# Last expert pass: the previous pass's scatter deferred into the up-projection banks, with the buffers, waits and order around it rearranged

A Trainium2 kernel in raw Bass, reviewed for correctness before it was run.

## The reference

~~~python
import math
import jax, jax.numpy as jnp
from jax import lax
import numpy as np
D_MODEL = 1024
BATCH = 1
SEQ = 256
DEPTH = 1
POOL_WIDTH = D_MODEL // 2
POOL_WINDOWS = (2, 4, 8, 16)
N_POOL_GROUPS = 4
POOL_GROUP = POOL_WIDTH // N_POOL_GROUPS
HEAD_DIM = 64
N_Q_HEADS = (D_MODEL // 2) // HEAD_DIM
N_KV_HEADS = N_Q_HEADS // 4
Q_PER_KV = N_Q_HEADS // N_KV_HEADS
ATTN_WIDTH = N_Q_HEADS * HEAD_DIM
KV_WIDTH = N_KV_HEADS * HEAD_DIM
WINDOW = 128
BLOCK = 128
N_BUCKETS = 32
MAX_DISTANCE = 128
N_EXPERTS = 32
TOP_K = 4
D_FF = D_MODEL
SWIGLU_LIMIT = 7.0
SWIGLU_ALPHA = 1.702
RMS_EPS = 1e-5
IN_WIDTH = POOL_WIDTH + ATTN_WIDTH + 2 * KV_WIDTH + 2 * D_MODEL
SPLITS = (POOL_WIDTH,
          POOL_WIDTH + ATTN_WIDTH,
          POOL_WIDTH + ATTN_WIDTH + KV_WIDTH,
          POOL_WIDTH + ATTN_WIDTH + 2 * KV_WIDTH,
          POOL_WIDTH + ATTN_WIDTH + 2 * KV_WIDTH + D_MODEL)
kernel_name = "hybrid_pool_swa_sink_moe"
def rmsnorm(x, g):
    xf = x.astype(jnp.float32)
    y = xf * lax.rsqrt(jnp.mean(xf * xf, axis=-1, keepdims=True) + RMS_EPS)
    return (y * g.astype(jnp.float32)).astype(x.dtype)
def t5_bucket(dist):
    max_exact = N_BUCKETS // 2
    d = np.maximum(dist, 1).astype(np.float32)
    large = max_exact + (np.log(d / max_exact) / math.log(MAX_DISTANCE / max_exact)
                         * (N_BUCKETS - max_exact)).astype(np.int32)
    large = np.minimum(large, N_BUCKETS - 1)
    return np.where(dist < max_exact, dist, large).astype(np.int32)
def multiscale_pool(u, pool_w, pool_scale):
    B, S, _ = u.shape
    ug = u.reshape(B, S, N_POOL_GROUPS, POOL_GROUP).astype(jnp.float32)
    cs = jnp.cumsum(ug, axis=1)
    cs0 = jnp.pad(cs, ((0, 0), (1, 0), (0, 0), (0, 0)))
    pos = jnp.arange(1, S + 1, dtype=jnp.float32)
    means = []
    for g, w in enumerate(POOL_WINDOWS):
        lo = jnp.pad(cs0[:, :S + 1 - w, g], ((0, 0), (w - 1, 0), (0, 0)))
        cnt = jnp.minimum(pos, float(w))[None, :, None]
        means.append((cs[:, :, g] - lo) / cnt)
    z = (jnp.stack(means, axis=2) - ug).astype(u.dtype)
    z = jnp.einsum('bsgc,gcd->bsgd', z, pool_w)
    return z.reshape(B, S, POOL_WIDTH) * pool_scale
def sliding_window_attention(q, k, v, sinks, rel_bias):
    B, S, _ = q.shape
    nb = S // BLOCK
    qb = q.reshape(B, nb, BLOCK, N_KV_HEADS, Q_PER_KV, HEAD_DIM)
    k4 = k.reshape(B, S, N_KV_HEADS, HEAD_DIM)
    v4 = v.reshape(B, S, N_KV_HEADS, HEAD_DIM)
    pad = ((0, 0), (BLOCK, 0), (0, 0), (0, 0))
    kp, vp = jnp.pad(k4, pad), jnp.pad(v4, pad)
    blk = (B, nb, BLOCK, N_KV_HEADS, HEAD_DIM)
    kb = jnp.concatenate([kp[:, :S].reshape(blk), k4.reshape(blk)], axis=2)
    vb = jnp.concatenate([vp[:, :S].reshape(blk), v4.reshape(blk)], axis=2)
    qi = np.arange(BLOCK)[:, None]
    kj = np.arange(2 * BLOCK)[None, :]
    dist = BLOCK + qi - kj
    in_band = (dist >= 0) & (dist < WINDOW)
    bucket = t5_bucket(np.clip(dist, 0, None))
    bias = jnp.transpose(rel_bias[bucket].astype(jnp.float32), (2, 0, 1))
    bias = bias.reshape(N_KV_HEADS, Q_PER_KV, BLOCK, 2 * BLOCK)
    kpos = (np.arange(nb)[:, None, None] - 1) * BLOCK + kj[None]
    mask = in_band[None] & (kpos >= 0)
    scores = jnp.einsum('bnqhgd,bnkhd->bnhgqk', qb, kb,
                        preferred_element_type=jnp.float32) * (HEAD_DIM ** -0.5)
    scores = jnp.where(mask[None, :, None, None], scores + bias[None, None], -1e30)
    sink = jnp.broadcast_to(sinks.astype(jnp.float32).reshape(1, 1, N_KV_HEADS, Q_PER_KV, 1, 1),
                            scores.shape[:-1] + (1,))
    probs = jax.nn.softmax(jnp.concatenate([scores, sink], axis=-1), axis=-1)[..., :-1]
    out = jnp.einsum('bnhgqk,bnkhd->bnqhgd', probs.astype(v.dtype), vb)
    return out.reshape(B, S, ATTN_WIDTH)
def clamped_swiglu(hu):
    glu, lin = hu[..., ::2], hu[..., 1::2]
    glu = jnp.minimum(glu, SWIGLU_LIMIT)
    lin = jnp.clip(lin, -SWIGLU_LIMIT, SWIGLU_LIMIT)
    return glu * jax.nn.sigmoid(SWIGLU_ALPHA * glu) * (lin + 1.0)
def moe(h, w_router, b_router, w_up, b_up, w_down, b_down):
    B, S, D = h.shape
    t = h.reshape(-1, D)
    logits = (t @ w_router + b_router).astype(jnp.float32)
    top_vals, top_idx = lax.top_k(logits, TOP_K)
    top_w = jax.nn.softmax(top_vals, axis=-1)
    gates = jnp.einsum('tk,tke->te', top_w, jax.nn.one_hot(top_idx, N_EXPERTS, dtype=jnp.float32))
    out = jnp.zeros((t.shape[0], D), jnp.float32)
    for e in range(N_EXPERTS):
        act = clamped_swiglu(t @ w_up[e] + b_up[e])
        out = out + gates[:, e:e + 1] * (act @ w_down[e] + b_down[e]).astype(jnp.float32)
    return out.astype(h.dtype).reshape(B, S, D)
def setup_inputs(seed: int = 0) -> dict:
    key = jax.random.key(seed)
    ks = jax.random.split(key, 20)
    f32 = jnp.float32
    n = lambda k, shape, s: jax.random.normal(k, shape, f32) * s
    return {
        "x": n(ks[0], (BATCH, SEQ, D_MODEL), 1.0),
        "norm1_g": 1.0 + n(ks[1], (DEPTH, D_MODEL), 0.02),
        "w_in": n(ks[2], (DEPTH, D_MODEL, IN_WIDTH), D_MODEL ** -0.5),
        "pool_w": n(ks[3], (DEPTH, N_POOL_GROUPS, POOL_GROUP, POOL_GROUP), POOL_GROUP ** -0.5),
        "pool_scale": 1.0 + n(ks[4], (DEPTH, POOL_WIDTH), 0.02),
        "w_pool_proj": n(ks[5], (DEPTH, POOL_WIDTH, D_MODEL), POOL_WIDTH ** -0.5),
        "sinks": n(ks[6], (DEPTH, N_Q_HEADS), 1.0),
        "w_attn_proj": n(ks[7], (DEPTH, ATTN_WIDTH, D_MODEL), ATTN_WIDTH ** -0.5),
        "w_out": n(ks[8], (DEPTH, D_MODEL, D_MODEL), D_MODEL ** -0.5),
        "norm2_g": 1.0 + n(ks[9], (DEPTH, D_MODEL), 0.02),
        "w_router": n(ks[10], (DEPTH, D_MODEL, N_EXPERTS), D_MODEL ** -0.5),
        "b_router": n(ks[11], (DEPTH, N_EXPERTS), 0.01),
        "w_up": n(ks[12], (DEPTH, N_EXPERTS, D_MODEL, 2 * D_FF), D_MODEL ** -0.5),
        "b_up": n(ks[13], (DEPTH, N_EXPERTS, 2 * D_FF), 0.01),
        "w_down": n(ks[14], (DEPTH, N_EXPERTS, D_FF, D_MODEL), D_FF ** -0.5),
        "b_down": n(ks[15], (DEPTH, N_EXPERTS, D_MODEL), 0.01),
        "rel_bias": n(ks[16], (N_BUCKETS, N_Q_HEADS), 0.5),
        "final_g": 1.0 + n(ks[17], (D_MODEL,), 0.02),
    }
def reference(x, norm1_g, w_in, pool_w, pool_scale, w_pool_proj, sinks, w_attn_proj, w_out,
              norm2_g, w_router, b_router, w_up, b_up, w_down, b_down, rel_bias, final_g):
    for l in range(DEPTH):
        h = rmsnorm(x, norm1_g[l])
        u, q, k, v, g_pool, g_attn = jnp.split(h @ w_in[l], SPLITS, axis=-1)
        y_pool = multiscale_pool(u, pool_w[l], pool_scale[l]) @ w_pool_proj[l]
        y_attn = sliding_window_attention(q, k, v, sinks[l], rel_bias) @ w_attn_proj[l]
        mixed = jax.nn.sigmoid(g_pool) * y_pool + jax.nn.sigmoid(g_attn) * y_attn
        x = x + mixed @ w_out[l]
        x = x + moe(rmsnorm(x, norm2_g[l]), w_router[l], b_router[l], w_up[l], b_up[l],
                    w_down[l], b_down[l])
    return rmsnorm(x, final_g)
_drawn_inputs = setup_inputs
def setup_inputs(seed=0):
    import zlib
    import numpy as np
    out = dict(_drawn_inputs(seed))
    spreads = {}
    factors = {'sinks': 2.829, 'b_up': 8.0, 'b_down': 8.0, 'final_g': 2.871}
    for name, (base, spread) in spreads.items():
        noise = np.random.default_rng([zlib.crc32(name.encode()), seed]).standard_normal(out[name].shape)
        drawn = base * np.exp(spread * noise) if base else spread * noise
        out[name] = __import__('jax').numpy.asarray(drawn.astype(out[name].dtype))
    for name, factor in factors.items():
        out[name] = (out[name] * factor).astype(out[name].dtype)
    return out
~~~

## The kernel before

This version passed the check below.

Parts that the change does not touch are left out, as marked.

~~~python
import math
from contextlib import ExitStack
import numpy as np
import concourse.bass as bass
from concourse import mybir
F32 = mybir.dt.float32
I32 = mybir.dt.int32
ALU = mybir.AluOpType
ACT = mybir.ActivationFunctionType
AX = mybir.AxisListType
P = 128
D = 1024
SEQ = 256
TT = SEQ // P
KD = D // P
POOL_WIDTH = 512
POOL_WINDOWS = (2, 4, 8, 16)
NG = len(POOL_WINDOWS)
PAD = max(POOL_WINDOWS)
HEADS, KV_HEADS, HD = 8, 2, 64
ATTN_WIDTH = HEADS * HD
KW = ATTN_WIDTH // P
WINDOW = 128
N_BUCKETS, MAX_DISTANCE = 32, 128
MASKED = -1e30
E, TOP_K = 32, 4
LIMIT, ALPHA, EPS = 7.0, 1.702, 1e-5
SLOTS = P // 2
PASSES = E // 2
ROUNDS = SEQ // SLOTS - 1
LISTED = 16
NJ, CH = 4, 512
CF = CH // 2
UNRANKED = 1024.0
R = 10
SLOT = KD * CH
LANDED = 16
BIAS_PASS = 2
C_U, C_KV, C_Q, C_GP, W_POOL, C_GPA, W_ATTN, C_GA, C_GA2, W_OUT0, W_OUT1 = range(11)
MIXER_LOADS = 11
W_IN_LOAD = [C_U, C_Q, C_KV, C_GP, C_GPA, C_GA, C_GA2]
GATE_POOL_AT = POOL_WIDTH + ATTN_WIDTH + 2 * KV_HEADS * HD
GATE_ATTN_AT = GATE_POOL_AT + D
KK, MH = 4, 2
UP_LOADS = 2 * KK
LOADS = UP_LOADS + 2 * MH
EXPERTS_AT = MIXER_LOADS + 1
ALL_LOADS = EXPERTS_AT + PASSES * LOADS
FIRST, LAST = 0, PASSES - 1
IN_PARTS = ([(FIRST, LOADS - 2), (FIRST, LOADS - 1), (FIRST + 1, 0), (FIRST + 1, 1), (FIRST + 1, 2), (FIRST + 1, 3)]
# ... lines 51 to 75 left out
LANDED_AT, LANDED_LOADS = count_landed()
UNITS = ([(f"xT{m}", "act") for m in range(4)]
# ... lines 78 to 88 left out
UNIT = {name: n for n, (name, _) in enumerate(UNITS)}
# ... lines 90 to 103 left out
def hybrid_block_kernel(nc, x, norm1_g, w_in, pool_w, pool_scale, w_pool_proj, sinks, w_attn_proj,
# ... lines 105 to 109 left out
    skew = nc.dram_tensor("skew", [HEADS, 3 * WINDOW], F32, kind="Internal").ap()
    with ExitStack() as ctx:
        def sb(name, shape, dt=F32):
            return ctx.enter_context(nc.sbuf_tensor(name, shape, dt))
        def sem(name):
            return ctx.enter_context(nc.semaphore(name))
        ring = sb("ring", [P, R, SLOT])
        bank = [ctx.enter_context(nc.psum_tensor(f"bank{i}", [P, CH], F32)) for i in range(8)]
# ... lines 118 to 246 left out
        bias_done, bias_added = sem("bias_done"), sem("bias_added")
        y0_copied, y1_copied = sem("y0_copied"), sem("y1_copied")
        ids_ready = sem("ids_ready")
        pick_ready, spread_ready, rows_ready = sem("pick_ready"), sem("spread_ready"), sem("rows_ready")
        gather_done, xg_copied = sem("gather_done"), sem("xg_copied")
        spreadT_done, spreadT_copied = sem("spreadT_done"), sem("spreadT_copied")
        scatter_done = sem("scatter_done")
        added = sem("added")
        scaled_ready, result0_ready, result1_ready = sem("scaled_ready"), sem("result0_ready"), sem("result1_ready")
        def emptied_at(name):
# ... lines 257 to 259 left out
                return x1T_ready, int(name[4:]) + 5
            if name == "squares":
                return std_ready, 2 * TT
            n = UNIT[name]
            by = UNITS[n][1]
            return emptied[by], sum(b == by for _, b in UNITS[:n + 1])
        def load_at(n):
            return full[n % R], LANDED * (n // R + 1)
        up_banks, down_banks, turn_bank, gather_bank = bank[0:4], bank[4:6], bank[6], bank[7]
        def scatter_bank(q, last):
            return bank[(6, 7, 4, 5)[q] if last else (6, 4, 5, 7)[q]]
        def gate_bufs(j, last):
            at = y if j % 2 and last else swi
            return [at[:, n * CF:(n + 1) * CF] for n in range(3)]
        def slot_of(load):
            return (EXPERTS_AT + load) % R
        block = ctx.enter_context(nc.Block())
        @block.sync
        def _(sp):
            def load_w_in(n, c):
                wide = min(CH, w_in_d.shape[1] - c * CH)
                sp.dma_start(ring[:, n % R, 0:KD * wide].rearrange("p (k n) -> p k n", k=KD),
                             w_in_d[:, c * CH:c * CH + wide].rearrange("(k p) n -> p k n", p=P)).then_inc(full[n % R], LANDED)
            def load_rows(n, src):
                sp.dma_start(ring[:, n % R, :].rearrange("p (k n) -> p k n", n=D),
                             src.rearrange("(k p) n -> p k n", p=P)).then_inc(full[n % R], LANDED)
            def load_expert(slot, load, pair):
# ... lines 287 to 303 left out
            def load_half(slot, g, load, h, landed):
# ... lines 305 to 309 left out
                else:
                    m = (load - UP_LOADS) // 2
                    src = w_down_d[2 * g + e:2 * g + e + 1, m * CH:(m + 1) * CH, :].rearrange("e (p k) n -> p (e k n)", p=P)
                sp.dma_start(ring[:, slot, part], src[:, part]).then_inc(landed, 16)
            def load_tail(n):
                src = w_down_d[2 * LAST:2 * LAST + 2, CH:2 * CH, n * CH:(n + 1) * CH].rearrange("e (p k) n -> p e k n", p=P)
# ... lines 316 to 340 left out
            def wait_freed(g, load):
# ... lines 342 to 347 left out
                elif kk == KK - 1:
                    sp.wait_ge(cols_done, NJ * (g + 1))
                else:
                    sp.wait_ge(up_done, (KK - 1) * g + kk + 1)
# ... lines 352 to 413 left out
        def _(pool):
# ... lines 415 to 435 left out
            for step in range(NG):
# ... lines 437 to 441 left out
                nc.gpsimd.tensor_tensor(dst[:, step:NG, PAD:], src[:, step:NG, PAD:],
                                        src[:, step:NG, PAD - far:PAD + SEQ - far], ALU.add).then_inc(summed, 1)
                src = dst
            for t in range(TT):
# ... lines 446 to 449 left out
            for j in range(NJ):
                glu, lin, sig = gate_bufs(j, True)
                pool.wait_ge(gated_ready, LAST * NJ + (j + 1))
                pool.wait_ge(sigmoid_ready, LAST * NJ + (j + 1))
                nc.gpsimd.tensor_tensor(hid[:, j * CF:(j + 1) * CF], lin, sig, ALU.mult).then_inc(hid_ready, 1)
            pool.wait_ge(extra_ready, 1)
            extras = pool.value_load(n_extra[0:1, 0:1], min_val=0, max_val=LISTED)
            pool.wait_ge(fin_loaded, 16)
            for t in range(TT):
                pool.wait_ge(added, (extras + PASSES) * 4 + (t - 3))
                nc.gpsimd.tensor_tensor(result[:, t, 0:CH], acc[:, t, 0:CH], fin_g[:, 0:CH], ALU.mult).then_inc(scaled_ready, 1)
        @block.scalar
        def _(act):
# ... lines 463 to 477 left out
            for m in range(4):
                act.wait_ge(unit_done, UNIT[f"xT{m}"] + 1)
                nc.scalar.copy(xT[:, 2 * m:2 * m + 2, :].rearrange("p k t -> p (k t)"), bank[UNIT[f"xT{m}"] % 8][:, :]).then_inc(emptied["act"], 1)
            act.dma_start(pwt, pool_w[0].rearrange("g c d -> c g d")).then_inc(pw_loaded, 16)
            act.dma_start(snk, sinks[0].partition_broadcast(P)).then_inc(sinks_loaded, 16)
            act.dma_start(w_rt, w_router[0].rearrange("(k p) e -> p k e", p=P)).then_inc(router_loaded, 16)
            act.dma_start(b_rt[:, :], b_router[0].partition_broadcast(P)).then_inc(router_loaded, 16)
            act.dma_start(g2, norm2_g[0].rearrange("(k p) -> p k", p=P), allow_slow_non_contiguous=True).then_inc(g2_loaded, 16)
            act.dma_start(psc, pool_scale[0].rearrange("(k p) -> p k", p=P), allow_slow_non_contiguous=True).then_inc(psc_loaded, 16)
            act.dma_start(g2x[:, :], norm2_g[0].rearrange("(p k) -> p k", p=P)).then_inc(g2x_loaded, 16)
            for i in range(2):
# ... lines 489 to 515 left out
            for i in range(1, 6, 2):
# ... lines 517 to 519 left out
                dst = dst.rearrange("p h k q -> p (h k q)") if i < 4 else dst.rearrange("p h q -> p (h q)")
                nc.scalar.copy(dst, bank[u % 8][:, :]).then_inc(emptied["act"], 1)
            for c in range(KD - 1, 2 * KD):
                gate_sigmoid(c)
            act.wait_ge(unit_done, UNIT[f"gate_attn{KD - 1}"] + 1)
            nc.scalar.copy(x1T[:, KD // 2:KD, :], xT[:, KD // 2:KD, :]).then_inc(xT_moved, 1)
            link(nc.scalar.activation(warm, eps, ACT.Sqrt))
            for c in range(KD):
# ... lines 528 to 536 left out
            for j in range(4):
                t, half = j % 2, j // 2
                act.wait_ge(unit_done, UNIT[f"back{j}"] + 1)
                nc.scalar.activation(x1r[:, t, :].rearrange("p (k c q) -> p k c q", k=KD, c=KD)[:, :, 4 * half:4 * half + 4, :],
                                     bank[UNIT[f"back{j}"] % 8][:, :].rearrange("p (c k q) -> p k c q", c=4, k=KD), ACT.Copy,
                                     scale=rstd[:, t:t + 1]).then_inc(emptied["act"], 1)
            link(nc.scalar.activation(warm, eps, ACT.Exp))
            for j in range(NJ):
                act.dma_start(bdn[j * E:(j + 1) * E, :], b_down[0][:, j * CF:(j + 1) * CF]).then_inc(bdn_loaded, 16)
            act.wait_ge(centred, 1)
            nc.scalar.activation(expd, dist_max, ACT.Exp).then_inc(expd_ready, 1)
            link(nc.scalar.activation(warm, eps, ACT.Sigmoid))
            def copy_spreadT(g):
                act.wait_ge(spreadT_done, g + 1)
                nc.scalar.copy(spreadT, down_banks[0][:, 0:SEQ]).then_inc(spreadT_copied, 1)
            def copy_hidT(g, m):
                act.wait_ge(hidT_done, g * MH + (m + 1))
                nc.scalar.copy(hidT[:, 4 * m:4 * m + 4, :].rearrange("p k s -> p (k s)"), turn_bank[:, :]).then_inc(hidT_copied, 1)
            def act_pass(g, biased=False, last=False):
                copy_spreadT(g)
                if biased:
                    act.wait_ge(gateT_done, 1)
                    nc.scalar.copy(gateT, down_banks[1][:, 0:SEQ]).then_inc(gateT_copied, 1)
                for j in range(NJ):
                    glu, lin, sig = gate_bufs(j, last)
                    act.wait_ge(glu_ready, g * NJ + (j + 1))
                    nc.scalar.activation(sig, glu, ACT.Sigmoid, scale=ALPHA).then_inc(sigmoid_ready, 1)
                for m in range(MH):
                    copy_hidT(g, m)
                act.wait_ge(down0_done, g + 1)
                nc.scalar.copy(y[:, 0:CH], down_banks[0][:, :]).then_inc(y0_copied, 1)
            for g in range(PASSES):
                act_pass(g, biased=(g == BIAS_PASS), last=(g == LAST))
            act.wait_ge(extra_ready, 1)
            extras = act.value_load(n_extra[0:1, 0:1], min_val=0, max_val=LISTED)
# ... lines 572 to 577 left out
            for n in range(2):
                for t in range(TT):
                    act.wait_ge(added, (extras + PASSES) * 4 + (2 * n + t - 3))
                    link(nc.scalar.activation(squares[:, t, n * CH:(n + 1) * CH], acc[:, t, n * CH:(n + 1) * CH], ACT.Square,
                                              accum_out=ss_half[:, t, n:n + 1]))
# ... lines 583 to 596 left out
        def _(pe):
            def begin(name):
# ... lines 599 to 601 left out
                return bank[n % 8]
            def keep_warm(b, n):
                for _ in range(n):
                    nc.tensor.matmul(b[:, 0:P], ident[:, :], ident[:, :], start=True, stop=True)
            pe.wait_ge(consts, 4)
            keep_warm(bank[UNIT["u1"]], 4)
            pe.wait_ge(g1_loaded, 16)
            nc.tensor.matmul(bank[UNIT["u0"]][:, 0:KD], g1_rows, ident[0:KD, 0:KD], start=True, stop=True).then_inc(g1_turned, 1)
            keep_warm(bank[UNIT["u1"]], 4)
            bs = [begin(f"xT{m}") for m in range(4)]
# ... lines 612 to 625 left out
            b = begin("bias_rows")
            nc.tensor.matmul(b[0:HEADS, 0:3 * WINDOW], rel, bmap, start=True, stop=True).then_inc(unit_done, 1)
            def chunk(n, wide=CH):
                return ring[:, n % R, 0:KD * wide].rearrange("p (k n) -> p k n", k=KD)
# ... lines 630 to 669 left out
            for blk, keys, groups in ((1, 2 * WINDOW, ((0, 1, 2, 3), (4, 5, 6, 7))), (0, WINDOW, (tuple(range(8)),))):
                for n, hs in enumerate(groups):
                    bs = [begin(f"scores{blk}_{2 * n + odd}") for odd in range(2)]
                    for at, h in enumerate(hs):
# ... lines 674 to 677 left out
                        if at >= len(hs) - 2:
                            ins.then_inc(unit_done, 1)
            def gated(kind, at, w_load, rhs, channels, rhs_ready):
                for c in channels:
                    n = W_IN_LOAD[(at + c * P) // CH]
# ... lines 683 to 772 left out
            pe.wait_ge(x1sq_ready, KD)
            squares_part(x1sq[1], False).then_inc(unit_done, 2)
            add_logits().then_inc(logits_done, 1)
            turn_back(0, [1, 2, 3]).then_inc(unit_done, 1)
# ... lines 777 to 783 left out
            nc.tensor.matmul(b[:, E:2 * E], ones, chosen[:, 0, :], start=True, stop=False)
            nc.tensor.matmul(b[:, E:2 * E], before, chosen[:, 1, :], start=False, stop=True).then_inc(unit_done, 1)
            b = begin("served")
            nc.tensor.matmul(b[:, 0:E], ones, chosen[:, 0, :], start=True, stop=False)
            nc.tensor.matmul(b[:, 0:E], ones, chosen[:, 1, :], start=False, stop=True).then_inc(unit_done, 1)
            def gather(g, lo, hi, b, done):
                pe.wait_ge(pick_ready, g + 1)
# ... lines 791 to 800 left out
            def turn_gate():
                pe.wait_ge(gate4_ready, 1)
                for t in range(TT):
                    ins = nc.tensor.transpose(down_banks[1][:, t * P:(t + 1) * P], gate4[:, t].rearrange("p j e -> p (j e)"), ident[:, :])
                ins.then_inc(gateT_done, 1)
            def down_bias(t):
                for j in range(NJ):
                    ins = nc.tensor.matmul(bank[4 + j][:, t * CF:(t + 1) * CF], gateT[j * E:(j + 1) * E, t * P:(t + 1) * P], bdn[j * E:(j + 1) * E, :],
                                           start=True, stop=True)
                ins.then_inc(bias_done, 1)
            def up_bias(g):
                pe.wait_ge(rows_ready, g + 1)
                for j in range(NJ):
                    nc.tensor.matmul(up_banks[j][:, :], row_buf[j * E:(j + 1) * E, 0:P], bup[j * E:(j + 1) * E, :], start=True,
                                     stop=False, skip_group_check=True)
            def turn_hid(g, m, pairs):
                pe.wait_ge(hid_ready, g * NJ + (NJ if pairs else 2 * (m + 1)))
                if m >= 1:
                    pe.wait_ge(hidT_copied, g * MH + m)
                for c in range(4):
                    part = hid[:, 4 * m + c::KD] if pairs else hid[:, m * CH + c:(m + 1) * CH:4]
                    ins = nc.tensor.transpose(turn_bank[:, c * P:(c + 1) * P], part, ident[:, :])
                ins.then_inc(hidT_done, 1)
            def scatter(g, q, last=False, parts=1):
                t, n = q % 2, q // 2
                for i in range(parts):
                    part = slice(i * CH // parts, (i + 1) * CH // parts)
                    if t == 0:
                        pe.wait_ge(*((y0_copied, g + 1) if n == 0 else (y1_copied, 2 * g + (2 if parts == 1 else i + 1))))
                    ins = nc.tensor.matmul(scatter_bank(q, last)[:, part], spreadT[:, t * P:(t + 1) * P],
                                           y[:, n * CH + part.start:n * CH + part.stop], start=True, stop=True)
                ins.then_inc(scatter_done, 1)
            def finish_pass_before(g):
                pe.wait_ge(xg_copied, g * 2 + 1)
                gather(g, 4, 8, gather_bank, gather_done)
                for q in range(4):
                    if q == 3:
                        pe.wait_ge(xg_copied, g * 2 + 2)
                    scatter(g - 1, q)
            def pe_pass(g, slot_load, following, split=False, first=False, second=False, pairs=False, biased=False, later=False):
                def up(k, j, w):
                    for e in range(2):
                        ins = nc.tensor.matmul(up_banks[j][e * SLOTS:(e + 1) * SLOTS, :], xgT[:, k, e * SLOTS:(e + 1) * SLOTS],
                                               w[e].rearrange("p (k n) -> p k n", k=2)[:, k % 2, j * CH:(j + 1) * CH],
                                               start=False, stop=(k == KD - 1), skip_group_check=True)
                    return ins
                for kk in range(KK):
                    if split and kk == KK - 1 or second and kk <= 1:
                        w = [ring[:, slot_of(g * LOADS + 2 * kk + e), :] for e in range(2)]
                    else:
                        w = [slot_load(2 * kk + e) for e in range(2)]
                    if first:
                        if kk == 0:
                            pe.wait_ge(begun_copied, 1)
                        if kk == 1:
                            pe.wait_ge(xg_copied, 1)
                        if kk == 2:
                            turn_spread(g)
                            pe.wait_ge(xg_copied, 2)
                    elif kk % 2 == 0:
                        pe.wait_ge(xg_copied, g * 2 + (kk // 2 + 1))
                    if not first and kk == 2:
                        pe.wait_ge(added, g * 4)
                        turn_spread(g)
                    if biased and kk == 2:
                        turn_gate()
                    if biased and kk == 3:
                        pe.wait_ge(bdn_loaded, 16 * NJ)
                        pe.wait_ge(spreadT_copied, g + 1)
                        pe.wait_ge(gateT_copied, 1)
                        for t in range(TT):
                            down_bias(t)
                    if kk < KK - 1:
                        for k in (2 * kk, 2 * kk + 1):
                            if second and kk <= 1:
                                pe.wait_ge((second_landed + third_landed)[k], 32)
                            for j in range(NJ):
                                ins = up(k, j, w)
                            if first:
                                ins.then_inc((rows_freed, up_done, rows2_freed, up_done, rows3_freed, up_done)[k], 1)
                            if first and k == 0:
                                pe.wait_ge(*emptied_at("served"))
                                gather(g, 2, 4, turn_bank, gather_done)
                            if first and k == 2:
                                gather(g, 4, 8, gather_bank, gather_done)
                        if not first:
                            ins.then_inc(up_done, 1)
                        if later and kk == 0:
                            finish_pass_before(g)
                    elif split:
                        for k in (2 * kk, 2 * kk + 1):
                            pe.wait_ge(last_up_landed[k % 2], 32)
                            for j in range(NJ):
                                ins = up(k, j, w)
                                if k == KD - 1:
                                    ins.then_inc(cols_done, 1)
                    else:
                        for j in range(NJ):
                            for k in (2 * kk, 2 * kk + 1):
                                ins = up(k, j, w)
                            ins.then_inc(cols_done, 1)
                if biased:
                    pe.wait_ge(bias_added, 2)
                if following and pairs:
                    gather(g + 1, 0, 4, gather_bank, gather_done)
                turn_hid(g, 0, pairs)
                if following and not pairs:
                    gather(g + 1, 0, 4, gather_bank, gather_done)
                if split:
                    keep_warm(gather_bank, 5)
                    turn_hid(g, 1, pairs)
                pe.wait_ge(hidT_copied, g * MH + 1)
                pe.wait_ge(spreadT_copied, g + 1)
                def down(k, n, w):
                    for e in range(2):
                        ins = nc.tensor.matmul(down_banks[n][e * SLOTS:(e + 1) * SLOTS, :], hidT[:, k, e * SLOTS:(e + 1) * SLOTS], w[e],
                                               start=(k == 0), stop=(k == KD - 1), skip_group_check=True)
                    return ins
                if split:
                    w = [ring[:, slot_of(g * LOADS + UP_LOADS + e), :].rearrange("p (k n) -> p k n", k=4) for e in range(2)]
                else:
                    w = [slot_load(UP_LOADS + e).rearrange("p (k n) -> p k n", k=4) for e in range(2)]
                for k in range(4):
                    if split and k % 2 == 0:
                        pe.wait_ge(last_down_landed[k // 2], 32)
                    if split and k == 0:
                        pe.wait_ge(hidT_copied, g * MH + 2)
                    for n in range(2):
                        ins = down(k, n, [w[e][:, k, n * CH:(n + 1) * CH] for e in range(2)])
                ins.then_inc(down_done, 1)
                if not split:
                    turn_hid(g, 1, pairs)
                pe.wait_ge(hidT_copied, g * MH + 2)
                if split:
                    last = [ring[:, slot_of(g * LOADS + LOADS - 2 + n), :].rearrange("p (e k n) -> p e k n", e=2, n=CH) for n in range(2)]
                    pe.wait_ge(tail_landed[0], 32)
                    for k in range(4, 8):
                        ins = down(k, 0, [last[0][:, e, k % 4, :] for e in range(2)])
                    ins.then_inc(down0_done, 1)
                    pe.wait_ge(tail_landed[1], 32)
                    for k in (4, 5):
                        down(k, 1, [last[1][:, e, k % 4, :] for e in range(2)])
                    for q in (0, 1):
                        scatter(g, q, last=True)
                    pe.wait_ge(tail_landed[2], 32)
                    for k in (6, 7):
                        ins = down(k, 1, [last[1][:, e, k % 4, :] for e in range(2)])
                    ins.then_inc(down_done, 1)
                    for q in (2, 3):
                        scatter(g, q, last=True, parts=2)
                else:
                    if first:
                        for h in range(2):
                            pe.wait_ge(early_landed[h], 32)
                        w = [ring[:, slot_of(LOADS - 2 + e), :].rearrange("p (k n) -> p k n", k=4) for e in range(2)]
                    else:
                        w = [slot_load(UP_LOADS + 2 + e).rearrange("p (k n) -> p k n", k=4) for e in range(2)]
                    for n in range(2):
                        for k in range(4, 8):
                            ins = down(k, n, [w[e][:, k % 4, n * CH:(n + 1) * CH] for e in range(2)])
                        ins.then_inc((down0_done, down_done)[n], 1)
                    if following:
                        up_bias(g + 1)
                    else:
                        for q in range(4):
                            scatter(g, q)
            pe.wait_ge(*emptied_at("back3"))
            keep_warm(gather_bank, 2)
            gather(0, 0, 2, gather_bank, begun)
            pe.wait_ge(bup_loaded, 16 * NJ)
            up_bias(0)
            def main_load(g):
# ... lines 973 to 985 left out
            with pe.If(extras > 0):
                with pe.Fori(0, extras) as t:
                    def slot_load(load):
# ... lines 989 to 992 left out
                        return ring[:, slot, :]
                    pe.wait_ge(added, (t + PASSES) * 4)
                    gather(t + PASSES, 0, 4, gather_bank, gather_done)
                    gather(t + PASSES, 4, 8, turn_bank, gather_done)
# ... lines 997 to 1001 left out
        def _(dve):
# ... lines 1003 to 1079 left out
            def gated(kind, c, n):
# ... lines 1081 to 1085 left out
                else:
# ... lines 1087 to 1089 left out
                    dve.wait_ge(*emptied_at(f"{kind}{c}"))
                    nc.vector.tensor_tensor(mixedT[:, c, :], mixedT[:, c, :], swi[:, 2 * CF:3 * CF], ALU.add).then_inc(mixed_ready, 1)
            for c in range(KD - 1):
                gated("gate_pool", c, c)
# ... lines 1094 to 1112 left out
            for c in range(KD):
# ... lines 1114 to 1116 left out
                else:
                    dve.wait_ge(unit_done, UNIT[f"outT{c - 4}"] + 1)
                nc.vector.tensor_tensor(x1T[:, c, :], x1T[:, c, :], b[:, (c // 4) * SEQ:(c // 4 + 1) * SEQ], ALU.add).then_inc(x1T_ready, 1)
                if 1 <= c < KD - 1:
                    dve.wait_ge(x1sq_ready, c + 1)
                    if c >= 2:
                        dve.wait_ge(x1sq_added, c - 1)
                    nc.vector.tensor_tensor(sq_sum, sq_sum, x1sq[c % 2], ALU.add).then_inc(x1sq_added, 1)
            dve.wait_ge(consts, 9)
            b = bank[UNIT["logits"] % 8]
            dve.wait_ge(parts_done, 1)
            nc.vector.tensor_copy(parts, b[:, 0:SEQ]).then_inc(parts_copied, 1)
            dve.wait_ge(std_ready, 2 * TT)
            nc.vector.reciprocal(rstd[:, 0:TT], std[:, 0:TT]).then_inc(rstd_ready, TT)
# ... lines 1131 to 1149 left out
            link(ins)
            nc.vector.tensor_tensor(chosen, above, equal, ALU.add).then_inc(chosen_ready, 1)
            nc.vector.tensor_tensor(dist_max, logits, top[:, :, 0:1].broadcast_to([P, TT, E]), ALU.subtract).then_inc(centred, 1)
            dve.wait_ge(chosen_ready, 1)
            b = unit("ranks")
            empties(nc.vector.scalar_tensor_tensor(rank[:, :, :].rearrange("p t e -> p (t e)"), chosen.rearrange("p t e -> p (t e)"),
                                                   -UNRANKED, b[:, 0:2 * E], ALU.mult, ALU.add))
            dve.wait_ge(*emptied_at("ranks"))
            pick4 = pick.rearrange("p t (e s) -> p t e s", e=2)
# ... lines 1159 to 1165 left out
                two = bass.ds(pair * 2, 2)
                dve.wait_ge(pick_ready, g + 1)
                nc.vector.tensor_tensor(spread4, pick4, gate[:, :, two].unsqueeze(3).broadcast_to([P, TT, 2, SLOTS]),
                                        ALU.mult).then_inc(spread_ready, 1)
            def build_rows(pair):
                nc.vector.tensor_copy(rows, ident_e[:, bass.ds(pair * 2, 2)].unsqueeze(2).broadcast_to([P, 2, SLOTS])).then_inc(rows_ready, 1)
            def scale_xg(lo, hi, b):
                return nc.vector.tensor_tensor(xgT[:, lo:hi, :], b[:, 0:(hi - lo) * P].rearrange("p (k s) -> p k s", k=hi - lo),
                                               g2x[:, lo:hi].unsqueeze(2).broadcast_to([P, hi - lo, P]), ALU.mult)
            def copy_xg(g, n, b):
                dve.wait_ge(gather_done, g * 2 + (n + 1))
                scale_xg(4 * n, 4 * n + 4, b).then_inc(xg_copied, 1)
            def add(q, last=False):
                t, n = q % 2, q // 2
                nc.vector.tensor_tensor(acc[:, t, n * CH:(n + 1) * CH], acc[:, t, n * CH:(n + 1) * CH],
                                        scatter_bank(q, last)[:, :], ALU.add).then_inc(added, 1)
            def add_bias(t):
                dve.wait_ge(bias_done, TT)
                for j in range(NJ):
                    ins = nc.vector.tensor_tensor(acc[:, t, j * CF:(j + 1) * CF], acc[:, t, j * CF:(j + 1) * CF],
                                                  bank[4 + j][:, t * CF:(t + 1) * CF], ALU.add)
                ins.then_inc(bias_added, 1)
            def prepare(g):
                build_pick(g + 1)
                dve.wait_ge(up_done, KK - 1 if g == FIRST else g * (KK - 1) + 1)
                build_rows(g + 1)
                dve.wait_ge(spreadT_done, g + 1)
                build_spread(g + 1, g + 1)
            def dve_pass(g, following, last=False):
                for j in range(NJ):
                    glu, lin, sig = gate_bufs(j, last)
                    sets = 2 if last else 1
                    dve.wait_ge(cols_done, g * NJ + (j + 1))
                    if j >= sets:
                        dve.wait_ge(hid_ready, g * NJ + (j + 1 - sets))
                    pairs = up_banks[j][:, :].rearrange("p (f two) -> p f two", two=2)
                    nc.vector.tensor_scalar(glu, pairs[:, :, 0], LIMIT, None, ALU.min).then_inc(glu_ready, 1)
                    nc.vector.tensor_scalar(lin, pairs[:, :, 1], -LIMIT, LIMIT, ALU.max, ALU.min).then_inc(lin_ready, 1)
                    dve.wait_ge(lin_ready, g * NJ + (j + 1))
                    nc.vector.scalar_tensor_tensor(lin, lin, 1.0, glu, ALU.add, ALU.mult).then_inc(gated_ready, 1)
                    if last:
                        continue
                    dve.wait_ge(gated_ready, g * NJ + (j + 1))
                    dve.wait_ge(sigmoid_ready, g * NJ + (j + 1))
                    nc.vector.tensor_tensor(hid[:, j * CF:(j + 1) * CF], lin, sig, ALU.mult).then_inc(hid_ready, 1)
                if following:
                    copy_xg(g + 1, 0, gather_bank)
                def copy_y1():
                    dve.wait_ge(down_done, g * MH + MH)
                    for i in range(2):
                        part = slice(i * CF, (i + 1) * CF)
                        nc.vector.tensor_copy(y[:, CH + part.start:CH + part.stop], down_banks[1][:, part]).then_inc(y1_copied, 1)
                if not last:
                    copy_y1()
                if following:
                    copy_xg(g + 1, 1, gather_bank)
                for q in range(4):
                    if last and q == 2:
                        copy_y1()
                    dve.wait_ge(scatter_done, g * 4 + (q + 1))
                    add(q, last)
            build_pick(0)
            dve.wait_ge(g2x_loaded, 16)
            empties(nc.vector.tensor_copy(served[:, :], unit("served")[:, 0:E]))
            build_rows(0)
            dve.wait_ge(begun, 1)
            scale_xg(0, 2, gather_bank).then_inc(begun_copied, 1)
            dve.wait_ge(expd_ready, 1)
            link(nc.vector.tensor_tensor(expd, expd, chosen, ALU.mult))
            link(nc.vector.tensor_reduce(gsum, expd, AX.X, ALU.add))
            link(nc.vector.reciprocal(ginv, gsum))
            nc.vector.tensor_tensor(gate[:, :, :], expd, ginv.unsqueeze(2).broadcast_to([P, TT, E]), ALU.mult).then_inc(gates_ready, 1)
            dve.wait_ge(gates_ready, 1)
            nc.vector.tensor_copy(gate4, gate[:, :, :].unsqueeze(2).broadcast_to([P, TT, NJ, E])).then_inc(gate4_ready, 1)
            dve.wait_ge(gather_done, 1)
            scale_xg(2, 4, turn_bank).then_inc(xg_copied, 1)
            build_spread(0, 0)
            copy_xg(0, 1, gather_bank)
            n_codes = ROUNDS * PASSES
            code, want, left = extra[:, 0:n_codes], extra[:, 48:48 + n_codes], extra[:, 96:96 + n_codes]
            fuller, best, live = extra[:, 144:160], extra[:, 160:176], extra[:, 176:192]
            count, code_i, round_i = extra[:, 192:193], extra[:, 208:224].bitcast(I32), extra[:, 224:240].bitcast(I32)
            nc.vector.tensor_scalar(code, ids0[:, 0:n_codes], -1.0, n_codes - UNRANKED, ALU.mult, ALU.add)
            dve.wait_ge(*emptied_at("served"))
            both = served[:, :].rearrange("p (g e) -> p g e", e=2)
# ... lines 1251 to 1277 left out
            with dve.If(extras > 0):
                with dve.Fori(0, extras) as t:
                    pair = dve.value_load(x_pair[0:1, bass.ds(t, 1)], min_val=0, max_val=PASSES - 1)
                    nc.vector.tensor_scalar(ids[:, :], ids0[:, :], x_off[:, bass.ds(t, 1)], None, ALU.add).then_inc(ids_ready, 1)
                    dve.wait_ge(ids_ready, t + 1)
                    build_pick(pair)
# ... lines 1284 to 1296 left out
_INS = ["x", "norm1_g", "w_in", "pool_w", "pool_scale", "w_pool_proj", "sinks", "w_attn_proj", "w_out", "norm2_g",
        "w_router", "b_router", "w_up", "b_up", "w_down", "b_down", "rel_bias", "final_g"]
def kernel(**inputs):
# ... lines 1300 to 1303 left out
    for name in _INS:
        a = np.ascontiguousarray(inputs[name])
        arrays[f"in_{name}"] = a
        args.append(nc.dram_tensor(f"in_{name}", a.shape, mybir.dt.from_np(a.dtype), kind="ExternalInput").ap())
    arrays["in_buckets"] = bucket_map()
    args.append(nc.dram_tensor("in_buckets", arrays["in_buckets"].shape, F32, kind="ExternalInput").ap())
    out = nc.dram_tensor("out", (1, SEQ, D), F32, kind="ExternalOutput").ap()
# ... lines 1311 to 1314 left out
~~~

## The change

The change takes pass 14's scatter matmuls out of the middle of the last pass's up-projection. They run after it, while VectorE, ScalarE and GpSimd compute the gated activation, and so replace the dummy matmuls that kept TensorE warm. Each deferred scatter lands in an up bank only after that bank's two gate reads are done, and VectorE adds the four banks to `acc` after the gate work. To keep pass 14's `y` and `spreadT` alive, the last pass takes its second gate buffer set from `m_buf` and puts its own transposed spread matrix into `gateT`. The final two column halves are then scattered after the last down matmul.

~~~diff
--- before.py
+++ after.py
@@ -268,10 +268,12 @@
         up_banks, down_banks, turn_bank, gather_bank = bank[0:4], bank[4:6], bank[6], bank[7]
         def scatter_bank(q, last):
             return bank[(6, 7, 4, 5)[q] if last else (6, 4, 5, 7)[q]]
         def gate_bufs(j, last):
-            at = y if j % 2 and last else swi
+            at = m_buf if j % 2 and last else swi
             return [at[:, n * CF:(n + 1) * CF] for n in range(3)]
+        def spreadT_of(last):
+            return gateT if last else spreadT
         def slot_of(load):
             return (EXPERTS_AT + load) % R
         block = ctx.enter_context(nc.Block())
         @block.sync
@@ -545,16 +547,16 @@
                 act.dma_start(bdn[j * E:(j + 1) * E, :], b_down[0][:, j * CF:(j + 1) * CF]).then_inc(bdn_loaded, 16)
             act.wait_ge(centred, 1)
             nc.scalar.activation(expd, dist_max, ACT.Exp).then_inc(expd_ready, 1)
             link(nc.scalar.activation(warm, eps, ACT.Sigmoid))
-            def copy_spreadT(g):
+            def copy_spreadT(g, last=False):
                 act.wait_ge(spreadT_done, g + 1)
-                nc.scalar.copy(spreadT, down_banks[0][:, 0:SEQ]).then_inc(spreadT_copied, 1)
+                nc.scalar.copy(spreadT_of(last), down_banks[0][:, 0:SEQ]).then_inc(spreadT_copied, 1)
             def copy_hidT(g, m):
                 act.wait_ge(hidT_done, g * MH + (m + 1))
                 nc.scalar.copy(hidT[:, 4 * m:4 * m + 4, :].rearrange("p k s -> p (k s)"), turn_bank[:, :]).then_inc(hidT_copied, 1)
             def act_pass(g, biased=False, last=False):
-                copy_spreadT(g)
+                copy_spreadT(g, last)
                 if biased:
                     act.wait_ge(gateT_done, 1)
                     nc.scalar.copy(gateT, down_banks[1][:, 0:SEQ]).then_inc(gateT_copied, 1)
                 for j in range(NJ):
@@ -820,25 +822,29 @@
                 for c in range(4):
                     part = hid[:, 4 * m + c::KD] if pairs else hid[:, m * CH + c:(m + 1) * CH:4]
                     ins = nc.tensor.transpose(turn_bank[:, c * P:(c + 1) * P], part, ident[:, :])
                 ins.then_inc(hidT_done, 1)
-            def scatter(g, q, last=False, parts=1):
+            def scatter(g, q, last=False, parts=1, late=False):
                 t, n = q % 2, q // 2
                 for i in range(parts):
                     part = slice(i * CH // parts, (i + 1) * CH // parts)
                     if t == 0:
                         pe.wait_ge(*((y0_copied, g + 1) if n == 0 else (y1_copied, 2 * g + (2 if parts == 1 else i + 1))))
-                    ins = nc.tensor.matmul(scatter_bank(q, last)[:, part], spreadT[:, t * P:(t + 1) * P],
+                    to = up_banks[q] if late else scatter_bank(q, last)
+                    ins = nc.tensor.matmul(to[:, part], spreadT_of(last)[:, t * P:(t + 1) * P],
                                            y[:, n * CH + part.start:n * CH + part.stop], start=True, stop=True)
                 ins.then_inc(scatter_done, 1)
             def finish_pass_before(g):
                 pe.wait_ge(xg_copied, g * 2 + 1)
                 gather(g, 4, 8, gather_bank, gather_done)
-                for q in range(4):
+                for q in range(4 if g < LAST else 0):
                     if q == 3:
                         pe.wait_ge(xg_copied, g * 2 + 2)
                     scatter(g - 1, q)
             def pe_pass(g, slot_load, following, split=False, first=False, second=False, pairs=False, biased=False, later=False):
+                def scatter_late(g, q):
+                    pe.wait_ge(lin_ready, g * NJ + q + 1)
+                    scatter(g - 1, q, late=True)
                 def up(k, j, w):
                     for e in range(2):
                         ins = nc.tensor.matmul(up_banks[j][e * SLOTS:(e + 1) * SLOTS, :], xgT[:, k, e * SLOTS:(e + 1) * SLOTS],
                                                w[e].rearrange("p (k n) -> p k n", k=2)[:, k % 2, j * CH:(j + 1) * CH],
@@ -859,9 +865,9 @@
                             pe.wait_ge(xg_copied, 2)
                     elif kk % 2 == 0:
                         pe.wait_ge(xg_copied, g * 2 + (kk // 2 + 1))
                     if not first and kk == 2:
-                        pe.wait_ge(added, g * 4)
+                        pe.wait_ge(*((y0_copied, g) if split else (added, g * 4)))
                         turn_spread(g)
                     if biased and kk == 2:
                         turn_gate()
                     if biased and kk == 3:
@@ -902,14 +908,18 @@
                 if biased:
                     pe.wait_ge(bias_added, 2)
                 if following and pairs:
                     gather(g + 1, 0, 4, gather_bank, gather_done)
+                if split:
+                    scatter_late(g, 0)
                 turn_hid(g, 0, pairs)
                 if following and not pairs:
                     gather(g + 1, 0, 4, gather_bank, gather_done)
                 if split:
-                    keep_warm(gather_bank, 5)
+                    scatter_late(g, 1)
+                    scatter_late(g, 2)
                     turn_hid(g, 1, pairs)
+                    scatter_late(g, 3)
                 pe.wait_ge(hidT_copied, g * MH + 1)
                 pe.wait_ge(spreadT_copied, g + 1)
                 def down(k, n, w):
                     for e in range(2):
@@ -939,14 +949,14 @@
                     ins.then_inc(down0_done, 1)
                     pe.wait_ge(tail_landed[1], 32)
                     for k in (4, 5):
                         down(k, 1, [last[1][:, e, k % 4, :] for e in range(2)])
-                    for q in (0, 1):
-                        scatter(g, q, last=True)
                     pe.wait_ge(tail_landed[2], 32)
                     for k in (6, 7):
                         ins = down(k, 1, [last[1][:, e, k % 4, :] for e in range(2)])
                     ins.then_inc(down_done, 1)
+                    for q in (0, 1):
+                        scatter(g, q, last=True)
                     for q in (2, 3):
                         scatter(g, q, last=True, parts=2)
                 else:
                     if first:
@@ -1174,12 +1184,12 @@
                                                g2x[:, lo:hi].unsqueeze(2).broadcast_to([P, hi - lo, P]), ALU.mult)
             def copy_xg(g, n, b):
                 dve.wait_ge(gather_done, g * 2 + (n + 1))
                 scale_xg(4 * n, 4 * n + 4, b).then_inc(xg_copied, 1)
-            def add(q, last=False):
+            def add(q, last=False, late=False):
                 t, n = q % 2, q // 2
                 nc.vector.tensor_tensor(acc[:, t, n * CH:(n + 1) * CH], acc[:, t, n * CH:(n + 1) * CH],
-                                        scatter_bank(q, last)[:, :], ALU.add).then_inc(added, 1)
+                                        (up_banks[q] if late else scatter_bank(q, last))[:, :], ALU.add).then_inc(added, 1)
             def add_bias(t):
                 dve.wait_ge(bias_done, TT)
                 for j in range(NJ):
                     ins = nc.vector.tensor_tensor(acc[:, t, j * CF:(j + 1) * CF], acc[:, t, j * CF:(j + 1) * CF],
@@ -1214,15 +1224,22 @@
                     dve.wait_ge(down_done, g * MH + MH)
                     for i in range(2):
                         part = slice(i * CF, (i + 1) * CF)
                         nc.vector.tensor_copy(y[:, CH + part.start:CH + part.stop], down_banks[1][:, part]).then_inc(y1_copied, 1)
-                if not last:
+                if last:
+                    for q in range(4):
+                        dve.wait_ge(scatter_done, (g - 1) * 4 + (q + 1))
+                        add(q, late=True)
+                if following:
                     copy_y1()
-                if following:
                     copy_xg(g + 1, 1, gather_bank)
+                if following and g + 1 == LAST:
+                    return
+                if last:
+                    copy_y1()
+                if not following and not last:
+                    copy_y1()
                 for q in range(4):
-                    if last and q == 2:
-                        copy_y1()
                     dve.wait_ge(scatter_done, g * 4 + (q + 1))
                     add(q, last)
             build_pick(0)
             dve.wait_ge(g2x_loaded, 16)
~~~

## The check

The check is the build for the chip, then a run in the instruction-level simulator with its race detector on. The run must end, and the outputs must be finite and agree with the reference within bounds. The ways it can end:

A. it passes
B. a data race: two accesses to the same memory (SBUF, PSUM or DRAM) that nothing orders, a PSUM bank conflict among them
C. a semaphore race: a wait that different increments can meet, or an increment or clear that is not ordered with a wait and can change what the wait sees
D. deadlock or hang: instructions wait on each other for ever, whether the build finds the cycle, the simulator stops, or the run times out
E. NaN or inf turns up in an output or on the way
F. wrong values: finite, but they differ from the reference by more than the check allows
G. a read of memory that was never written or still holds another tile's data, or an access out of bounds
H. the build refuses the kernel: no space, an operand or instruction that the hardware rules do not allow, or a check of the builder such as low-precision accumulation
I. the chip stops the program with an error

## The review, before the run

Numbers used: PASSES = 16, LAST = 15, NJ = 4. Pass 14 is the one whose scatter is deferred.

**`acc`, the place of least trust.** VectorE now performs both sets of adds inside `dve_pass(15)`. First come four `add(q, late=True)`, then `copy_y1()`, then four `add(q, last)`. Each last add reads the `acc` slice that the late add with the same q wrote.

Until now every pass-to-pass step on `acc` went through TensorE. `pe.wait_ge(added, g * 4)` came before the pass's scatters, and VectorE then waited on `scatter_done`. For the split pass that wait has become `(y0_copied, g)`, so nothing on TensorE waits for `added >= 60` any more.

The waits VectorE makes between late add 0 and last add 0 are these:
- `scatter_done` 58 to 60: TensorE waited on `lin_ready` 62 to 64, `y1_copied` 30 and hid signals, all raised without the late adds.
- `down_done` 32: depends on `hidT_copied`, `spreadT_copied` and `tail_landed`, none downstream of a late add.
- `scatter_done` 61: TensorE waited on `y0_copied` 16, from ScalarE after `down0_done`.

None of these proves that late add 0 has finished writing, and VectorE never waits on `added` itself. The same holds for q = 1, which adds no further wait. For q = 2 and 3, TensorE waits on `y1_copied` 31 and 32. VectorE raises those after the late adds, so those slices are ordered.

Program order is not enough. The Trainium skill's page "VectorE: DVE Perf Modes" says the drain does not make a same-engine read-after-write safe. It also reports that one intervening op hid the stale read on silicon. Here three adds or fewer and two copies intervene, so values would probably be right, but that is not a recorded ordering.

The kernel itself puts an explicit wait on such pairs even with an op between: `dve.wait_ge(x1sq_added, c - 1)` after an `x1T` add, and `dve.wait_ge(chosen_ready, 1)` after `dist_max`. A race detector should flag `acc[:, 0, 0:CH]`.

**Up banks: safe.** `scatter_late` waits for `lin_ready` 60 + q + 1. The `glu` read is earlier on the same in-order engine, and `add_bias` already relies on one increment covering earlier reads. Later writers in the extras wait for `added` 64.

**Banks 4 to 7: safe.**
- Bank 4: `turn_spread(15)` follows `y0_copied` 15, and the down matmuls follow `spreadT_copied` 16.
- Bank 5: the down matmuls follow `y1_copied` 30, and scatter 3 follows `y1_copied` 32.
- Bank 6: last scatter 0 follows `hidT_copied` 32.
- Bank 7: last scatter 1 follows `xg_copied` 32.

**`y`, `spreadT`, `gateT`: safe.** Late scatters read pass 14's `y` before the down matmuls that release its next writers. `gateT` was last read in pass 2, and its new write follows `spreadT_done` 16. Both are used as [P, SEQ].

**`m_buf`: not fully visible.** Its declaration and aliases are left out. Columns 0 to 767 are needed. Reuse at j = 3 is guarded by `hid_ready` 62.

**Counts and progress: safe.** `scatter_done` and `added` both reach 56 through pass 13, then 60 and 64. Final waits from 61 still mean the final slice. `lin_ready` 63 and 64 need only GpSimd's `hid_ready` 61 and 62, and `copy_xg(15, 1)` gets `gather_done` 32 after the first up group. No cycle appears. The early `return` at `g + 1 == LAST` skips exactly the four adds that move.

**Numerics:** the sum order into `acc` is unchanged. Scatters use `start=True, stop=True`, so no old bits matter.

Chances: A 17%, B 73%, C 2%, D 2%, E 1%, F 2%, G 2%, H 1%, I 0%.

Forecast: B.

## The result

The version failed with a data race.

~~~text
RaceCondition: Single-core race (core 0)
READ(acc) without proper synchronization with prior op WRITE(acc) which is DVE instruction #566, but this READ is only synchronized with DVE instructions through #565.
Prior Instruction I-5674 : DVE TensorTensor wait:S[scatter_done]>=57 out=[dt.float32@acc_set:[[2048, 128], [1, 512]]] in=[dt.float32@acc_set:[[2048, 128], [1, 512]], dt.float32@bank0_set:[[512, 128], [1, 512]]] op=AluOpType.add  update:S[added]++1
Current Instruction I-5685 : DVE TensorTensor wait:S[scatter_done]>=61 out=[dt.float32@acc_set:[[2048, 128], [1, 512]]] in=[dt.float32@acc_set:[[2048, 128], [1, 512]], dt.float32@bank6_set:[[512, 128], [1, 512]]] op=AluOpType.add  update:S[added]++1
~~~

## The repair

A later version passed the same check. Against the failing version:

~~~diff
--- before.py
+++ after.py
@@ -1223,27 +1223,25 @@
                 def copy_y1():
                     dve.wait_ge(down_done, g * MH + MH)
                     for i in range(2):
                         part = slice(i * CF, (i + 1) * CF)
                         nc.vector.tensor_copy(y[:, CH + part.start:CH + part.stop], down_banks[1][:, part]).then_inc(y1_copied, 1)
                 if last:
                     for q in range(4):
                         dve.wait_ge(scatter_done, (g - 1) * 4 + (q + 1))
                         add(q, late=True)
+                copy_y1()
                 if following:
-                    copy_y1()
                     copy_xg(g + 1, 1, gather_bank)
                 if following and g + 1 == LAST:
                     return
                 if last:
-                    copy_y1()
-                if not following and not last:
-                    copy_y1()
+                    dve.wait_ge(added, g * 4)
                 for q in range(4):
                     dve.wait_ge(scatter_done, g * 4 + (q + 1))
                     add(q, last)
             build_pick(0)
             dve.wait_ge(g2x_loaded, 16)
             empties(nc.vector.tensor_copy(served[:, :], unit("served")[:, 0:E]))
             build_rows(0)
             dve.wait_ge(begun, 1)
             scale_xg(0, 2, gather_bank).then_inc(begun_copied, 1)
~~~

## Which parts matter

Each of these was run through the same check:

- only the part of the repair at lines 1232 to 1233 (from `if following:`) of the failing version: failed with a data race ("RaceCondition: Single-core race (core 0) / WRITE(y) without proper synchronization with prior op WRITE(y) which is DVE instruction #570, but this WRITE is only synchronized with DVE instructions through #565. / Prior Instruction I-5682 : DVE TensorCopy wait:S[down_done]>=32 out=[dt.float32@y_set+512:[[1024, 128], [1, 256]]] in=[dt.float32@bank5_set:[[512, 128], [1, 256]]]  update:S[y1_copied]++1")
- only the part of the repair at lines 1238 to 1240 (from `copy_y1()`) of the failing version: deadlocked ("DeadlockException: Deadlock detected! / simulate(): machine quiescent with 29 timeline(s) still parked — deadlock: /   core 0 I-1103: parked on DeviceAcquire { device: Engine { engine: Activation, component: WAIT_STAGE }, role: OTHER, parts: DeviceParts { mask: 65535, mode: 0 } }")

## Why

**The fault.** Two instructions on VectorE touch `acc[:, 0, 0:CH]`, and no semaphore orders them. In the last pass (g = 15) `dve_pass` first runs the deferred adds:

`dve.wait_ge(scatter_done, (g - 1) * 4 + (q + 1))` then `add(q, late=True)`

Next comes `copy_y1()`, and then `add(q, last)`. For q = 0 the two waits are 14·4 + 1 = 57 and 15·4 + 1 = 61, which are the values in the report. I-5674 is late add 0 and I-5685 is last add 0. Both read and write the same slice of `acc`.

**Why the frontier is #565.** Late adds 0 to 3 take VectorE numbers #566 to #569, and the two halves of `copy_y1()` take #570 and #571. The run of the first part confirms this count, since it names the TensorCopy waiting on `down_done` 32 as #570. The instruction before #566 is the j = 3 `scalar_tensor_tensor`, which raises `gated_ready` to 64.

That increment does reach last add 0:
- GpSimd waits for it and raises `hid_ready` to 64.
- TensorE turns the second half of `hid`, and ScalarE copies it.
- The down matmuls follow, then `y0_copied` 16, then `scatter(15, 0)`, which raises `scatter_done` to 61.

Nothing on that path waits for a late add. The order is therefore proved through #565 and no further.

**What removed the old order.** Before the change TensorE waited for `added >= 60` in pass 15 before any scatter of that pass, so `scatter_done` 61 carried the earlier adds with it. The change made that wait `(y0_copied, g) if split`. The deferred scatters need this, because they run later than that point. No other wait on `added` was put between the two sets of adds.

By the same reading q = 1 is also unordered, while q = 2 and 3 are covered: scatter 2 waits for `y1_copied` 31 and 32, raised by #570 and #571, and scatter 3 follows it on TensorE. The report names only the first pair.

**The repair.** `dve.wait_ge(added, g * 4)` is the cure. `added` is 56 after pass 13's adds, and the four late adds bring it to 60. The wait holds the last adds until those writes have completed. This is a real order, not a silenced check. Placed after `copy_y1()`, it does not delay the release of scatters 2 and 3.

The rest merges three calls of `copy_y1()` into one. Each kind of pass still copies once, in the same place, so these lines have nothing to do with the race.

**The parts.** The first part adds the common `copy_y1()` but leaves the one under `if last:`. The last pass then copies twice, and the second copy writes `y` over #570 with nothing ordering it. This race comes before last add 0, so that run says nothing about `acc`.

The second part brings the wait but takes away the last pass's only copy. In code order, TensorE's `scatter(15, 2)` waits for `y1_copied` 31 before it can raise `scatter_done` to 63. VectorE's add q = 2 in `dve_pass(15)` waits for 63. Passes 0 to 14 raise `y1_copied` to 30 and no call is left to raise it further, so TensorE waits for ever and VectorE waits for TensorE. No `acc` race was reported in that run, although scatters 0 and 1 do not need the missing copy. That fits the wait being the cure, but the message does not show that last adds 0 and 1 were reached.

The smallest repair is to keep the failing version and add `dve.wait_ge(added, g * 4)` after `copy_y1()` under `if last:`. It is not run alone, but it gives VectorE the same instruction order as the passing version.

**Not settled.** The report does not show whether the simulated values were wrong. The deadlock text names a parked Activation instruction, I-1103, which cannot be placed in the code shown.

## On a chip

Harm is unlikely but not excluded. The Trainium skill's page "VectorE: DVE Perf Modes" says the drain does not make a same-engine read-after-write safe, yet stale reads were measured between consecutive ops and one intervening op removed them; here #567 to #571 stand between the write and the read. No chip run of this kernel is shown.

## The review in hindsight

The review was right in letter, buffer and slice. The deciding step was to take the removed wait seriously ("nothing on TensorE waits for `added >= 60` any more") and then follow every remaining wait between late add 0 and last add 0 back to its source. It found that "None of these proves that late add 0 has finished writing". The report's frontier of #565 is that same conclusion.

It also rightly cleared q = 2 and 3 through `y1_copied`, and did not let program order on one engine stand in for a semaphore. It used the kernel's own `x1sq_added` and `chosen_ready` waits as evidence that such pairs need one.

The buffers and banks it called safe were left as they were by the repair, and the later version passed; `m_buf`, which it left open, caused no failure either. There is no real flaw in the argument.

## What to carry to other kernels

When a wait is moved or weakened so that work can be deferred, list every pair of accesses that it ordered, not only the buffers it was moved for. An accumulator updated twice by one engine may have been ordered only by a round trip through another engine. Off TensorE, trace each wait left between the two updates back through every engine it depends on: if no such chain starts at the completion of the first update, or of a later compute instruction on its in-order engine, and no explicit drain of that engine stands between them, add a wait, such as one on that update's own completion semaphore, or an explicit drain. When one call is merged from several branches, count how often each kind of pass makes it: twice gave a race here, and none gave a deadlock.
